# A change to a kernel

A Trainium2 kernel in Tile for eight cores. Each change is traced through the code before it is run; then its result is given, and at the end why.

## The inputs

From the reference program:

~~~python
D_MODEL = 1024
BATCH = 1
SEQ = 256
DEPTH = 2
MLA_HEADS = 6
MLA_NOPE = 64
MLA_ROPE = 32
MLA_V = 64
MLA_Q_RANK = 256
MLA_KV_RANK = 128
ATTN_Q_BLOCK = 128
RET_HEADS = 5
RET_DK = 64
RET_DV = 64
RET_CHUNK = 128
MOBA_HEADS = 5
MOBA_DH = 64
MOBA_BLOCK = 256
MOBA_TOPK = 3
MOBA_Q_CHUNK = 64
ROPE_THETA = 10000.0
LN_EPS = 1e-5
RMS_EPS = 1e-6
D_FF = 2816
N_EXPERTS = 8
TOP_K = 2
D_FF_EXPERT = 3584
DN_ALPHA = (2 * DEPTH) ** 0.25
DN_BETA = (8 * DEPTH) ** -0.25
W_MLA_OUT = MLA_HEADS * MLA_V
W_RET_OUT = RET_HEADS * RET_DV
W_MOBA_OUT = MOBA_HEADS * MOBA_DH
MIX_WIDTH = W_MLA_OUT + W_RET_OUT + W_MOBA_OUT
IN_SIZES = (MLA_Q_RANK, MLA_KV_RANK, MLA_ROPE,
            RET_HEADS * RET_DK, RET_HEADS * RET_DK, RET_HEADS * RET_DV, RET_HEADS * RET_DV,
            MOBA_HEADS * MOBA_DH, MOBA_HEADS * MOBA_DH, MOBA_HEADS * MOBA_DH)
D_IN = sum(IN_SIZES)
N_DENSE = (DEPTH + 1) // 2
N_MOE = DEPTH // 2
kernel_name = "hymba_mla_retnet_moba_deepnorm_moe"
~~~

The reference program's inputs, by name, type and shape, before any split over the cores:

~~~text
x: bfloat16 [1, 256, 1024]
ln_emb_g: bfloat16 [1024]
ln_emb_b: bfloat16 [1024]
w_in: bfloat16 [2, 1024, 2656]
q_norm_g: bfloat16 [2, 256]
kv_norm_g: bfloat16 [2, 128]
w_uq: bfloat16 [2, 256, 576]
w_ukv: bfloat16 [2, 128, 768]
beta_mla: bfloat16 [2, 384]
beta_moba: bfloat16 [2, 320]
w_o: bfloat16 [2, 1024, 1024]
ln1_g: bfloat16 [2, 1024]
ln1_b: bfloat16 [2, 1024]
ffn_w_gate: bfloat16 [1, 1024, 2816]
ffn_w_up: bfloat16 [1, 1024, 2816]
ffn_w_down: bfloat16 [1, 2816, 1024]
router: bfloat16 [1, 1024, 8]
exp_w_gate: bfloat16 [1, 8, 1024, 3584]
exp_w_up: bfloat16 [1, 8, 1024, 3584]
exp_w_down: bfloat16 [1, 8, 3584, 1024]
ln2_g: bfloat16 [2, 1024]
ln2_b: bfloat16 [2, 1024]
~~~

## The kernel

This version passes the check below. Parts that the changes do not touch are left out, as marked.

~~~python
import contextlib
import itertools
import math
import numpy as np
import ml_dtypes
import concourse.bass as bass
from concourse import mybir
BF = mybir.dt.bfloat16
F32 = mybir.dt.float32
HF = mybir.dt.float16
ET = mybir.EngineType
ACT = mybir.ActivationFunctionType
OP = mybir.AluOpType
AX = mybir.AxisListType
GR = [list(range(8))]
A8 = ("core_a", "core_b", "hbm")
ALPHA = 4.0 ** 0.25
NARM = 128
MISC = 16
def input_shard_spec():
    return {
        "w_o": (None, None, A8),
        "ffn_w_gate": (None, None, A8),
        "ffn_w_up": (None, None, A8),
        "ffn_w_down": (None, A8, None),
        "exp_w_gate": (None, ("core_a", "core_b"), None, "hbm"),
        "exp_w_up": (None, ("core_a", "core_b"), None, "hbm"),
        "exp_w_down": (None, ("core_a", "core_b"), "hbm", None),
    }
def kinds_of(r):
    return [["mla", "mla"], ["mla", "mla"], ["mla", "mla"], ["ret", "ret"], ["ret", "ret"],
            ["ret", "moba"], ["moba", "moba"], ["moba", "moba"]][r]
def head_ids(r):
    first = [0, 2, 4, 0, 2, None, 1, 3][r]
    return [4, 0] if r == 5 else [first, first + 1]
def rope_np(dim):
    pos = np.arange(256, dtype=np.float32)
    inv = (10000.0 ** (-np.arange(0, dim, 2, dtype=np.float32) / dim)).astype(np.float32)
    ang = pos[None, :] * inv[:, None]
    c, s = np.cos(ang), np.sin(ang)
    return np.concatenate([c, c], 0), np.concatenate([-s, s], 0)
def tables():
    f = np.zeros((8, 128, 512 + 768 + MISC), np.float32)
    b = np.zeros((8, 128, 128), np.float32)
    p = np.arange(128)
    q0, k0 = p[:, None], np.arange(128)[None, :]
    q1, k1 = 128 + p[:, None], np.arange(256)[None, :]
    for r in range(8):
        kinds, ids = kinds_of(r), head_ids(r)
        c, s = np.ones((128, 256), np.float32), np.zeros((128, 256), np.float32)
        if kinds[0] == "mla":
            cc, ss = rope_np(32)
            c, s = np.tile(cc, (4, 1)), np.tile(ss, (4, 1))
            for m in range(128):
                i = m % 32
                b[r, i if m < 64 else (i + 16) % 32, m] = 1.0
        else:
            cc, ss = rope_np(64)
            for h in range(2):
                if kinds[h] == "ret":
                    c[64 * h:64 * h + 64], s[64 * h:64 * h + 64] = cc, ss
            for m in range(128):
                b[r, (m // 64) * 64 + (m % 64 + 32) % 64, m] = 1.0
        f[r, :, 0:256], f[r, :, 256:512] = c, s
        for h in range(2):
            t = f[r, :, 512 + 384 * h:512 + 384 * h + 384]
            if kinds[h] == "ret":
                lg = math.log(1.0 - 2.0 ** (-5.0 - ids[h]))
                d = np.arange(256)[None, :] - p[:, None]
                t[:, 0:256] = np.where(d >= 0, np.exp(lg * np.maximum(d, 0)) * 0.125, 0.0)
                d = np.arange(128)[None, :] - p[:, None]
                t[:, 256:384] = np.where(d >= 0, np.exp(lg * np.maximum(d, 0)) * 0.125, 0.0)
            else:
                sl = 2.0 ** (-8.0 * (ids[h] + 1.0) / 5) if kinds[h] == "moba" else 0.0
                t[:, 0:128] = np.where(k0 <= q0, -sl * (q0 - k0), -1e30)
                t[:, 128:384] = np.where(k1 <= q1, -sl * (q1 - k1), -1e30)
        m = f[r, :, 1280:]
        m[:, 0], m[:, 1], m[:, 2] = 1e-6, 1e-5, 96e-6
    return f, b.astype(ml_dtypes.bfloat16)
def consts():
    p = np.arange(128)
    ident = np.eye(128, dtype=np.float32)
    o1024 = np.full((128, 128), 1.0 / 1024, np.float32)
    ones = np.ones((128, 128), np.float32)
    onesc = np.where(p[:, None] >= 64, 1.0, 0.0) * np.ones((128, 128))
    c = np.concatenate([ident, o1024, ones, onesc], 1).astype(np.float32)
    own = np.zeros((8, 128, 2, 8), np.float32)
    for r in range(8):
        for j in range(2):
            own[r, :, j, 2 * (r // 2) + j] = 1.0
    return c.astype(ml_dtypes.bfloat16), own
def kernel(tc, ins, outs):
    nc = tc.nc
    out = outs[0]
    pid = nc.partition_id()
    tabf_np, tabb_np = tables()
    cst_np, own_np = consts()
    tabf_d = nc.inline_tensor(tabf_np, name="tabf")
    tabb_d = nc.inline_tensor(tabb_np, name="tabb")
    cst_d = nc.inline_tensor(cst_np, name="cstb")
    own_d = nc.inline_tensor(own_np, name="ownm")
    V, S, T, G = nc.vector, nc.scalar, nc.tensor, nc.gpsimd
    const = tc.sbuf_pool(name="const", bufs=1)
    big = tc.sbuf_pool(name="big", bufs=1)
    work = tc.sbuf_pool(name="work", bufs=1)
    psum = tc.psum_pool(name="psum", bufs=8)
    with const as const, big as big, work as work, psum as psum, tc.manual_schedule(engines={ET.SP}):
        def bank(n=512):
            t = psum.tile([128, 512], F32, name="ps")
            return t
        tabf = const.tile([128, 1280 + MISC], F32, name="tabf")
        tabb = const.tile([128, 128], BF, name="tabb")
        cst = const.tile([128, 512], BF, name="cst")
        ownm = const.tile([128, 2, 8], F32, name="ownm")
        ident, o1024, ones, onesc = (cst[:, 128 * i:128 * i + 128] for i in range(4))
        C_, S_ = tabf[:, 0:256], tabf[:, 256:512]
        eps6, eps5, eps96 = (tabf[:, 1280 + i:1281 + i] for i in range(3))
        zero = const.tile([128, 1], F32, name="zero")
        V.memset(zero[:], 0.0)
        eps5c = const.tile([128, 1], F32, name="eps5c")
        V.memset(eps5c[:], 1e-5)
        S.preload_act_table(ACT.Sqrt)
        va = const.tile([16, 128], BF, name="va")
        vb = const.tile([128, 128], BF, name="vb")
        vecA = const.tile([128, 16], F32, name="vecA")
        vecs = const.tile([128, 128], F32, name="vecs")
        G.memset(vb[:], 1.0)
        wg_e = big.tile([128, 2, 8, 1792], BF, name="wg_e")
        wu_e = big.tile([128, 2, 8, 1792], BF, name="wu_e")
        xT = [work.tile([128, 8, 256], HF, name=f"xT{i}") for i in range(2)]
        gat = work.tile([128, 8, 256], HF, name="gat")
        wrt = const.tile([128, 8, 8], BF, name="wrt")
        early0 = tc.sbuf_pool(name="early0", bufs=1)
        early1 = tc.sbuf_pool(name="early1", bufs=1, side="right")
        eps_ = [early0.__enter__(), early1.__enter__()]
        ep = eps_[0]
        xem = tc.sbuf_pool(name="xem", bufs=1, side="right")
        xin = xem.__enter__().tile([128, 2, 1024], BF, name="xin")
        win = [eps_[l].tile([128, 8, 512], BF, name=f"win{l}") for l in range(2)]
        wos = work.tile([128, 10, 128], HF, name="wos")
        wo = [eps_[l].tile([128, 8, 128], BF, name=f"wo{l}") for l in range(2)]
        wuq = [eps_[l].tile([128, 2, 192], BF, name=f"wuq{l}") for l in range(2)]
        wukv = [eps_[l].tile([128, 256], BF, name=f"wukv{l}") for l in range(2)]
        fg = ep.tile([128, 8, 352], BF, name="fg")
        fu = ep.tile([128, 8, 352], BF, name="fu")
        fd = ep.tile([128, 3, 1024], BF, name="fd")
        nc.sync.dma_start(out=xin[:], in_=ins["x"][0].rearrange("(a p) f -> p a f", p=128))
        nc.scalar.dma_start(out=cst[:], in_=cst_d[:, :])
        nc.scalar.dma_start(out=va[0:8, :], in_=ins["ln_emb_g"][:].rearrange("(k f) -> k f", f=128))
        nc.scalar.dma_start(out=va[8:16, :], in_=ins["ln_emb_b"][:].rearrange("(k f) -> k f", f=128))
        G.dma_start(out=tabb[:], in_=tabb_d[bass.ds(pid, 1), :, :].rearrange("o p f -> (o p) f"))
        G.dma_start(out=tabf[:], in_=tabf_d[bass.ds(pid, 1), :, :].rearrange("o p f -> (o p) f"))
        G.dma_start(out=vb[96:100, :], in_=ins["q_norm_g"].rearrange("l (k f) -> (l k) f", f=128))
        G.dma_start(out=vb[100:102, :], in_=ins["kv_norm_g"][:, :])
        for l in range(2):
            G.dma_start(out=vb[80 + 8 * l:83 + 8 * l, :], in_=ins["beta_mla"][l].rearrange("(k f) -> k f", f=128))
            G.dma_start(out=vb[85 + 8 * l:86 + 8 * l, 64:128], in_=ins["beta_moba"][l:l + 1, 0:64])
            G.dma_start(out=vb[86 + 8 * l:88 + 8 * l, :], in_=ins["beta_moba"][l, 64:320].rearrange("(k f) -> k f", f=128))
        for i, n in enumerate(["ln1_g", "ln1_b", "ln2_g", "ln2_b"]):
            G.dma_start(out=vb[16 + 16 * i:32 + 16 * i, :], in_=ins[n].rearrange("l (k f) -> (l k) f", f=128))
        G.dma_start(out=ownm[:], in_=own_d[bass.ds(pid, 1), :, :, :].rearrange("o p j e -> (o p) j e"))
        G.dma_start(out=wrt[:], in_=ins["router"][0].rearrange("(k p) e -> p k e", p=128))
        def load_win(l):
            w = ins["w_in"][l].rearrange("(k p) c -> p k c", p=128)
            for arm in tc.SwitchCoreId([ET.SP], n=NARM):
                r = arm.logical % 8
                kinds, ids = kinds_of(r), head_ids(r)
                if kinds[0] == "mla":
                    nc.sync.dma_start(out=win[l][:, :, 0:416], in_=w[:, :, 0:416])
                    nc.sync.dma_start(out=wuq[l][:], in_=ins["w_uq"][l, :, 192 * r:192 * r + 192].rearrange("(k p) c -> p k c", p=128))
                    nc.sync.dma_start(out=wukv[l][:], in_=ins["w_ukv"][l, :, 256 * r:256 * r + 256])
                elif kinds == ["ret", "moba"]:
                    for c in range(3):
                        nc.sync.dma_start(out=win[l][:, :, 128 * c:128 * c + 64], in_=w[:, :, 416 + 320 * c + 256:416 + 320 * c + 320])
                        nc.sync.dma_start(out=win[l][:, :, 128 * c + 64:128 * c + 128], in_=w[:, :, 1696 + 320 * c:1696 + 320 * c + 64])
                    nc.sync.dma_start(out=win[l][:, :, 384:448], in_=w[:, :, 1376 + 256:1376 + 320])
                else:
                    base = (416 if kinds[0] == "ret" else 1696) + 64 * ids[0]
                    for c in range(4 if kinds[0] == "ret" else 3):
                        nc.sync.dma_start(out=win[l][:, :, 128 * c:128 * c + 128], in_=w[:, :, base + 320 * c:base + 320 * c + 128])
        def load_wo(l):
            nc.sync.dma_start(out=wo[l][:], in_=ins["w_o"][l].rearrange("(k p) c -> p k c", p=128))
        load_win(0)
# ... lines 184 to 189 left out
        load_wo(1)
        wd = {}
        def bulk_chunks():
            for e in range(2):
                for c in range(7):
                    sl = slice(256 * c, 256 * c + 256)
                    yield wg_e[:, e, :, sl], ins["exp_w_gate"][0, e, :, sl].rearrange("(k p) c -> p k c", p=128)
                    yield wu_e[:, e, :, sl], ins["exp_w_up"][0, e, :, sl].rearrange("(k p) c -> p k c", p=128)
                for c in range(7):
                    yield wd[e][:, 2 * c:2 * c + 2, :], ins["exp_w_down"][0, e, 256 * c:256 * c + 256, :].rearrange("(k p) c -> p k c", p=128)
        chunks = bulk_chunks()
        def release(n, after=None):
            for dst, src in itertools.islice(chunks, n):
                d = nc.sync.dma_start(out=dst, in_=src)
                if after is not None:
                    tc.add_manual_dep(d.ins, after.ins.name, mybir.DependencyInfo(mybir.DependencyClass.Sync, mybir.DependencyReason.DATA), reason="paced behind the exchange")
        release(2)
        with tc.sbuf_pool(name="emb", bufs=1, side="right") as em:
            pa = bank()
            T.matmul(pa[:, 0:16], va[:], ident[0:16, 0:16], start=True, stop=True)
            V.tensor_copy(vecA[:], pa[:, 0:16])
            xn = em.tile([128, 2, 1024], HF, name="xn")
            for a in range(2):
                st = em.tile([128, 2, 6], F32, name=f"st{a}")
                mv = em.tile([128, 2], F32, name=f"mv{a}")
                rs = em.tile([128, 1], F32, name=f"rs{a}")
# ... lines 216 to 234 left out
        V.tensor_copy(vecs[:], pv[:, 0:128])
        def prep_wo(l):
            w, w0 = wos, wo[l]
            bcol = vecs[:, 80 + 8 * l:88 + 8 * l]
            V.tensor_tensor(w[:, 0:8, :], w0[:], bcol.unsqueeze(2).broadcast_to([128, 8, 128]), OP.mult)
            V.memset(w[:, 8:10, :], 0.0)
            V.tensor_copy(w[0:64, 8, :], w[0:64, 5, :])
            V.tensor_copy(w[64:128, 9, :], w[64:128, 5, :])
        def allgather(dst, src):
            with tc.collective(replica_groups=GR, shared_outs=[dst[:]], sems=1) as cc:
                n = cc.remote_dma_broadcast_einops(dst[:], src[:], remote_sem=cc.sems[0], repeat="R p f -> S p R f")
                cc.wait_inc(cc.sems[0], n, acquire=[dst[:]])
        def alltoall(dst, src):
            with tc.collective(replica_groups=GR, shared_outs=[dst[:]], sems=1) as cc:
                n = cc.remote_dma_broadcast_einops(dst[:], src[:], remote_sem=cc.sems[0], rearrange="R p S f -> S p R f")
                cc.wait_inc(cc.sems[0], n, acquire=[dst[:]])
        def attention(l, x, oT, ap):
            W = win[l]
            uq = ap.tile([128, 2, 256], BF, name="uq")
            ukn = ap.tile([128, 128], BF, name="ukn")
            q = ap.tile([128, 256], HF, name="q")
            k = ap.tile([128, 256], HF, name="k")
            qr = ap.tile([128, 256], HF, name="qr")
            kr = ap.tile([128, 256], HF, name="kr")
            tA = ap.tile([128, 256], F32, name="tA")
            tB = ap.tile([128, 256], F32, name="tB")
            cq = ap.tile([128, 2, 256], HF, name="cq")
            ckv = ap.tile([128, 256], HF, name="ckv")
            sq = ap.tile([128, 3, 256], BF, name="sq")
            rkv = ap.tile([128, 256], F32, name="rkv")
            rt = ap.tile([128, 4], F32, name="rt")
            v = ap.tile([128, 2, 128], HF, name="v")
            z = ap.tile([128, 2, 384], F32, name="z")
            P = ap.tile([128, 2, 384], HF, name="P")
            PT = ap.tile([128, 2, 384], HF, name="PT")
            nm = ap.tile([128, 2, 2], F32, name="nm")
            sm = ap.tile([128, 2, 2], F32, name="sm")
            gs = ap.tile([128, 2, 128], F32, name="gs")
            on = ap.tile([128, 2, 128], F32, name="on")
            ob = ap.tile([128, 2, 128], HF, name="ob")
            bs = ap.tile([128, 2, 6], F32, name="bs")
            ba = ap.tile([128, 2, 2, 2], F32, name="ba")
            rg = ap.tile([128, 2, 2], F32, name="rg")
            def proj(ps, c0, c1):
                for kt in range(8):
                    T.matmul(ps, W[:, kt, c0:c1], x[:, kt, :], start=kt == 0, stop=kt == 7)
            def rope_rows(dst, n, plain, swapped):
                V.tensor_tensor(tA[0:n, :], plain, C_[0:n, :], OP.mult)
                V.tensor_tensor(tB[0:n, :], swapped, S_[0:n, :], OP.mult)
                V.tensor_tensor(dst, tA[0:n, :], tB[0:n, :], OP.add)
# ... lines 285 to 417 left out
        def mixer_out(l, x, oa, y, ap):
            w = wos
            sq = ap.tile([128, 6, 256], BF, name="osq")
            rA = ap.tile([128, 256], F32, name="rA")
            rC = ap.tile([128, 256], F32, name="rC")
            t1 = ap.tile([128, 256], F32, name="t1")
            t2 = ap.tile([128, 256], F32, name="t2")
            i0 = V.tensor_tensor(sq[:, 0:3, :], oa[:, 0:3, :], oa[:, 0:3, :], OP.mult)
            release(2, i0)
            S.activation(sq[:, 3:6, :], oa[:, 5:8, :], ACT.Square, bias=zero[:])
            pA, pB, pC, sA, sC = bank(), bank(), bank(), bank(), bank()
            for i in range(3):
                T.matmul(pA[:, 0:256], w[:, i, :], oa[:, i, :], start=i == 0, stop=i == 2)
            for i, (wi, oi) in enumerate(((3, 3), (4, 4), (8, 5))):
                T.matmul(pB[:, 0:256], w[:, wi, :], oa[:, oi, :], start=i == 0, stop=i == 2)
            for i, (wi, oi) in enumerate(((9, 5), (6, 6), (7, 7))):
                T.matmul(pC[:, 0:256], w[:, wi, :], oa[:, oi, :], start=i == 0, stop=i == 2)
            for i in range(3):
                T.matmul(sA[:, 0:256], ones, sq[:, i, :], start=i == 0, stop=i == 2)
            for i in range(3):
                T.matmul(sC[:, 0:256], ones if i else onesc, sq[:, 3 + i, :], start=i == 0, stop=i == 2)
            for p_, r_, n in ((sA, rA, 384), (sC, rC, 320)):
                S.activation(r_[:], p_[:, 0:256], ACT.Sqrt, bias=eps6, scale=1.0 / n)
                V.reciprocal(r_[:], r_[:])
            xo = x[:, bass.ds(pid, 1), :].rearrange("p o f -> p (o f)")
            V.scalar_tensor_tensor(t2[:], xo, ALPHA, pB[:, 0:256], OP.mult, OP.add)
            V.tensor_tensor(t1[:], pA[:, 0:256], rA[:], OP.mult)
            V.tensor_tensor(t2[:], t2[:], t1[:], OP.add)
            V.tensor_tensor(t1[:], pC[:, 0:256], rC[:], OP.mult)
            V.tensor_tensor(y[:], t2[:], t1[:], OP.add)
        def layernorm(ya, xo, gc, bc, ap, n=0):
            sq = ap.tile([128, 8, 256], BF, name="lsq")
            mb = ap.tile([128, 256], HF, name="lmb")
            rb = ap.tile([128, 256], HF, name="lrb")
            t = ap.tile([128, 256], F32, name="lt")
            xh = xo
            i0 = V.tensor_tensor(sq[:, 0:5, :], ya[:, 0:5, :], ya[:, 0:5, :], OP.mult)
            release(n, i0)
            S.activation(sq[:, 5:8, :], ya[:, 5:8, :], ACT.Square, bias=zero[:])
            pm, pq = bank(), bank()
            for kt in range(8):
                T.matmul(pm[:, 0:256], o1024, ya[:, kt, :], start=kt == 0, stop=kt == 7)
            for kt in range(8):
                T.matmul(pq[:, 0:256], o1024, sq[:, kt, :], start=kt == 0, stop=kt == 7)
            S.activation(t[:], pm[:, 0:256], ACT.Square, bias=zero[:])
            V.tensor_copy(mb[:], pm[:, 0:256])
            V.tensor_tensor(t[:], pq[:, 0:256], t[:], OP.subtract)
            S.activation(t[:], t[:], ACT.Sqrt, bias=eps5)
            with nc.allow_low_precision("fp16 keeps 11 bits of the reciprocal deviation") if hasattr(nc, "allow_low_precision") else contextlib.nullcontext():
                V.reciprocal(rb[:], t[:])
            for kt in range(8):
                V.tensor_tensor(xh[:, kt, :], ya[:, kt, :], mb[:], OP.subtract)
                V.tensor_tensor(xh[:, kt, :], xh[:, kt, :], rb[:], OP.mult)
                S.activation(xo[:, kt, :], xh[:, kt, :], ACT.Identity, bias=vecs[:, bc + kt:bc + kt + 1], scale=vecs[:, gc + kt:gc + kt + 1])
        def ffn_hidden(x, wg, wu, widths, hT, gate, ap):
            c = 0
            for i, n in enumerate(widths):
                pg, pu = bank(), bank()
                for kt in range(8):
                    T.matmul(pg[0:n, 0:256], wg(kt, c, n), x[:, kt, :], start=kt == 0, stop=kt == 7)
                for kt in range(8):
                    T.matmul(pu[0:n, 0:256], wu(kt, c, n), x[:, kt, :], start=kt == 0, stop=kt == 7)
                s = ap.tile([128, 256], F32, name=f"fs{i % 2}")
                S.activation(s[0:n, :], pg[0:n, 0:256], ACT.Silu, bias=zero[0:n, :])
                if gate is not None:
                    V.tensor_tensor(s[0:n, :], s[0:n, :], gate, OP.mult)
                V.tensor_tensor(hT(i)[0:n, :], s[0:n, :], pu[0:n, 0:256], OP.mult)
                c += n
        def ffn_down(terms, part):
            for ct in range(8):
                if ct % 2 == 0:
                    pd = bank()
                dst = pd[:, (ct % 2) * 256:(ct % 2) * 256 + 256]
                for i, (w, h) in enumerate(terms):
                    T.matmul(dst, w(ct), h, start=i == 0, stop=i == len(terms) - 1)
                (S.copy if ct % 2 else V.tensor_copy)(part[:, ct, :], dst)
        def combine(x, rcv, y):
            ps = bank()
            for r_ in range(8):
                T.matmul(ps[:, 0:256], ident, rcv[:, r_, :], start=r_ == 0, stop=r_ == 7)
            xo = x[:, bass.ds(pid, 1), :].rearrange("p o f -> p (o f)")
            V.scalar_tensor_tensor(y[:], xo, ALPHA, ps[:, 0:256], OP.mult, OP.add)
        def mixer(l, x, xo):
            with tc.sbuf_pool(name=f"at{l}", bufs=1, side="right") as ap:
                oT = ap.tile([128, 256], HF, name="oT")
                prep_wo(l)
                attention(l, x, oT, ap)
                allgather(gat, oT)
            with tc.sbuf_pool(name=f"mx{l}", bufs=1, side="right") as ap:
                y = ap.tile([128, 256], HF, name="y")
                mixer_out(l, x, gat, y, ap)
                ya = ap.tile([128, 8, 256], HF, name="ya")
                allgather(ya, y)
                layernorm(ya, xo, 16 + 8 * l, 32 + 8 * l, ap, 5 if l == 0 else 100 if 1 in wd else 0)
        mixer(0, xT[0], xT[1])
        y = work.tile([128, 256], HF, name="yf")
        with tc.sbuf_pool(name="ff", bufs=1, side="right") as ap:
            h = ap.tile([128, 3, 256], BF, name="h")
            part = ap.tile([128, 8, 256], HF, name="part")
            ffn_hidden(xT[1], lambda kt, c, n: fg[:, kt, c:c + n], lambda kt, c, n: fu[:, kt, c:c + n], [128, 128, 96], lambda i: h[:, i, :], None, ap)
            ns = [128, 128, 96]
            ffn_down([(lambda ct, i=i: fd[0:ns[i], i, 128 * ct:128 * ct + 128], h[0:ns[i], i, :]) for i in range(3)], part)
            alltoall(gat, part)
            combine(xT[1], gat, y)
        with tc.sbuf_pool(name="ff2", bufs=1, side="right") as ap:
            ya = ap.tile([128, 8, 256], HF, name="ya")
            allgather(ya, y)
            layernorm(ya, xT[0], 48, 64, ap, 5)
        early0.__exit__(None, None, None)
        mid = tc.sbuf_pool(name="mid", bufs=1)
        wd_e0 = mid.__enter__().tile([128, 14, 1024], BF, name="wd_e0")
        wd[0] = wd_e0
        mixer(1, xT[0], xT[1])
        early1.__exit__(None, None, None)
        with tc.sbuf_pool(name="late", bufs=1, side="right") as lp:
            x = xT[1]
            wd_e1 = lp.tile([128, 14, 1024], BF, name="wd_e1")
            wd[1] = wd_e1
            gt = lp.tile([128, 2, 2], BF, name="gt")
            with tc.sbuf_pool(name="rt", bufs=1, side="right") as ap:
                pl = bank()
                for b in range(2):
                    for kt in range(8):
                        T.matmul(pl[:, 8 * b:8 * b + 8], x[:, kt, 128 * b:128 * b + 128], wrt[:, kt, :], start=kt == 0, stop=kt == 7)
                lg = ap.tile([128, 2, 8], F32, name="lg")
                m8 = ap.tile([128, 2, 8], F32, name="m8")
                w8 = ap.tile([128, 2, 8], F32, name="w8")
                k8 = ap.tile([128, 2, 8], F32, name="k8")
                s1 = ap.tile([128, 2], F32, name="s1")
                g2 = ap.tile([128, 2, 2], F32, name="g2")
                V.tensor_copy(lg[:], pl[:, 0:16].rearrange("p (b e) -> p b e", b=2))
                release(100)
                for b in range(2):
                    V.max(m8[:, b, :], lg[:, b, :])
                    V.tensor_scalar(k8[:, b, :], lg[:, b, :], m8[:, b, 1:2], None, OP.is_ge)
                    V.tensor_scalar(w8[:, b, :], lg[:, b, :], m8[:, b, 0:1], None, OP.subtract)
                S.activation(w8[:], w8[:], ACT.Exp, bias=zero[:])
                V.tensor_tensor(w8[:], w8[:], k8[:], OP.mult)
                V.tensor_reduce(s1[:], w8[:], AX.X, OP.add)
                V.reciprocal(s1[:], s1[:])
                for j in range(2):
                    V.tensor_tensor(k8[:], w8[:], ownm[:, j:j + 1, :].broadcast_to([128, 2, 8]), OP.mult)
                    V.tensor_reduce(g2[:, :, j], k8[:], AX.X, OP.add)
                V.tensor_tensor(gt[:], g2[:], s1[:].unsqueeze(2).broadcast_to([128, 2, 2]), OP.mult)
            part = xT[0]
            with tc.sbuf_pool(name="ex", bufs=1, side="right") as ap:
                hs = [ap.tile([128, 14, 256], BF, name=f"he{j}") for j in range(2)]
                gb = ap.tile([128, 2, 256], BF, name="gb")
                pg = bank()
                for j in range(2):
                    for b in range(2):
                        T.matmul(pg[:, 256 * j + 128 * b:256 * j + 128 * b + 128], gt[:, b, j:j + 1].broadcast_to([128, 128]), ident, start=True, stop=True)
                V.tensor_copy(gb[:], pg[:, :].rearrange("p (j t) -> p j t", j=2))
                for j in range(2):
                    ffn_hidden(x, lambda kt, c, n: wg_e[:, j, kt, c:c + n], lambda kt, c, n: wu_e[:, j, kt, c:c + n], [128] * 14, lambda i: hs[j][:, i, :], gb[:, j, :], ap)
                terms = [(lambda ct, i=i: wd_e0[:, i, 128 * ct:128 * ct + 128], hs[0][:, i, :]) for i in range(14)]
                terms += [(lambda ct, i=i: wd_e1[:, i, 128 * ct:128 * ct + 128], hs[1][:, i, :]) for i in range(14)]
                ffn_down(terms, part)
            alltoall(gat, part)
            combine(x, gat, y)
            with tc.sbuf_pool(name="fin", bufs=1, side="right") as ap:
                ya = ap.tile([128, 8, 256], HF, name="ya")
                allgather(ya, y)
                layernorm(ya, xT[0], 56, 72, ap)
                ot = ap.tile([128, 2, 1024], BF, name="ot")
                for a in range(2):
                    for kt in range(8):
                        if kt % 4 == 0:
                            pt = bank()
                        T.matmul(pt[:, (kt % 4) * 128:(kt % 4) * 128 + 128], xT[0][:, kt, 128 * a:128 * a + 128], ident, start=True, stop=True)
                        if kt % 4 == 3:
                            (S.copy if kt > 4 else V.tensor_copy)(ot[:, a, 128 * (kt - 3):128 * kt + 128], pt[:])
                    nc.sync.dma_start(out=out[0, 128 * a:128 * a + 128, :], in_=ot[:, a, :])
        mid.__exit__(None, None, None)
~~~

## The check

Each version is built for the chip and then run in the instruction-level simulator with its race detector on. The run must end, and the outputs must be finite and agree with the reference within bounds. A version can fail by a data race, a semaphore race, a deadlock, NaN or inf, wrong values, a read of memory that it has not written, or a refusal by the build. The simulator fills memory that was never written with NaN and refuses most reads of bytes that still belong to an earlier tile. Tile gives a tile its slot at its first write; tiles of one tag take their slots in the order in which the code first writes them, while other ready work may be reordered; a deadlock over slots is found when the kernel is built. The race detector takes semaphore waits and drains, with what follows from them, as order. Queue order serves between TensorE's matmuls and transposes, except in the row-tile case below; on another engine it does not order a compute instruction's write after an earlier compute instruction's read, whatever the distance. It also counts as data races, when nothing orders them, two engines on one PSUM bank and 32-partition quadrant, reads included; two matmuls from different row tiles of one tiling mode into one bank and quadrant; and two Pool instructions in which different Q7 cores both read or both write the same 16 partitions, the cores being counted from each operand's start partition. A wait on an engine's compute instruction covers its earlier compute instructions. Most reads of SBUF or PSUM bytes last written under another tensor's name are refused, padding included.

## Change 1, to the kernel above

~~~diff
--- before.py
+++ after.py
@@ -75,7 +75,7 @@
                 t[:, 0:128] = np.where(k0 <= q0, -sl * (q0 - k0), -1e30)
                 t[:, 128:384] = np.where(k1 <= q1, -sl * (q1 - k1), -1e30)
         m = f[r, :, 1280:]
-        m[:, 0], m[:, 1], m[:, 2] = 1e-6, 1e-5, 96e-6
+        m[:, 0], m[:, 1], m[:, 2], m[:, 3] = 1e-6, 1e-5, 96e-6, 1e-5 / (ALPHA * ALPHA)
     return f, b.astype(ml_dtypes.bfloat16)
 def consts():
     p = np.arange(128)
@@ -83,38 +83,46 @@
     o1024 = np.full((128, 128), 1.0 / 1024, np.float32)
     ones = np.ones((128, 128), np.float32)
     onesc = np.where(p[:, None] >= 64, 1.0, 0.0) * np.ones((128, 128))
-    c = np.concatenate([ident, o1024, ones, onesc], 1).astype(np.float32)
-    own = np.zeros((8, 128, 2, 8), np.float32)
-    for r in range(8):
-        for j in range(2):
-            own[r, :, j, 2 * (r // 2) + j] = 1.0
-    return c.astype(ml_dtypes.bfloat16), own
+    triu = np.where(p[:, None] < p[None, :], 1.0, 0.0)
+    iota1 = np.tile(np.arange(1, 257, dtype=np.float32), (128, 1))
+    i32 = np.arange(32)
+    summ = [np.where(((p[:, None] % 16) * 2 + b) == i32[None, :], 1.0, 0.0) for b in range(2)]
+    c = np.concatenate([ident, o1024, ones, onesc, triu, iota1] + summ, 1).astype(np.float32)
+    m4 = np.where((p[:, None] % 32) == (p[None, :] % 32), 0.25, 0.0).astype(np.float32)
+    return c.astype(ml_dtypes.bfloat16), m4
 def kernel(tc, ins, outs):
     nc = tc.nc
     out = outs[0]
     pid = nc.partition_id()
     tabf_np, tabb_np = tables()
-    cst_np, own_np = consts()
+    cst_np, m4_np = consts()
     tabf_d = nc.inline_tensor(tabf_np, name="tabf")
     tabb_d = nc.inline_tensor(tabb_np, name="tabb")
     cst_d = nc.inline_tensor(cst_np, name="cstb")
-    own_d = nc.inline_tensor(own_np, name="ownm")
+    m4_d = nc.inline_tensor(m4_np, name="m4")
     V, S, T, G = nc.vector, nc.scalar, nc.tensor, nc.gpsimd
     const = tc.sbuf_pool(name="const", bufs=1)
     big = tc.sbuf_pool(name="big", bufs=1)
     work = tc.sbuf_pool(name="work", bufs=1)
-    psum = tc.psum_pool(name="psum", bufs=8)
+    psum = tc.psum_pool(name="psum", bufs=4)
     with const as const, big as big, work as work, psum as psum, tc.manual_schedule(engines={ET.SP}):
-        def bank(n=512):
-            t = psum.tile([128, 512], F32, name="ps")
+        extra_cm = tc.psum_pool(name="psx", bufs=4)
+        pools = [psum, extra_cm.__enter__()]
+        turn = itertools.count()
+        def bank():
+            t = pools[next(turn) % len(pools)].tile([128, 512], F32, name="ps")
             return t
         tabf = const.tile([128, 1280 + MISC], F32, name="tabf")
         tabb = const.tile([128, 128], BF, name="tabb")
-        cst = const.tile([128, 512], BF, name="cst")
-        ownm = const.tile([128, 2, 8], F32, name="ownm")
-        ident, o1024, ones, onesc = (cst[:, 128 * i:128 * i + 128] for i in range(4))
+        cst = const.tile([128, 960], BF, name="cst")
+        m4 = const.tile([128, 128], F32, name="m4")
+        g4 = const.tile([128, 2, 256], BF, name="g4")
+        b4 = const.tile([128, 2, 256], BF, name="b4")
+        ident, o1024, ones, onesc, triu = (cst[:, 128 * i:128 * i + 128] for i in range(5))
+        iota1 = cst[:, 640:896]
+        summ = [cst[:, 896 + 32 * b:928 + 32 * b] for b in range(2)]
         C_, S_ = tabf[:, 0:256], tabf[:, 256:512]
-        eps6, eps5, eps96 = (tabf[:, 1280 + i:1281 + i] for i in range(3))
+        eps6, eps5, eps96, epsa = (tabf[:, 1280 + i:1281 + i] for i in range(4))
         zero = const.tile([128, 1], F32, name="zero")
         V.memset(zero[:], 0.0)
         eps5c = const.tile([128, 1], F32, name="eps5c")
@@ -129,7 +137,7 @@
         wu_e = big.tile([128, 2, 8, 1792], BF, name="wu_e")
         xT = [work.tile([128, 8, 256], HF, name=f"xT{i}") for i in range(2)]
         gat = work.tile([128, 8, 256], HF, name="gat")
-        wrt = const.tile([128, 8, 8], BF, name="wrt")
+        wrt = const.tile([128, 8, 10], BF, name="wrt")
         early0 = tc.sbuf_pool(name="early0", bufs=1)
         early1 = tc.sbuf_pool(name="early1", bufs=1, side="right")
         eps_ = [early0.__enter__(), early1.__enter__()]
@@ -158,8 +166,13 @@
             G.dma_start(out=vb[86 + 8 * l:88 + 8 * l, :], in_=ins["beta_moba"][l, 64:320].rearrange("(k f) -> k f", f=128))
         for i, n in enumerate(["ln1_g", "ln1_b", "ln2_g", "ln2_b"]):
             G.dma_start(out=vb[16 + 16 * i:32 + 16 * i, :], in_=ins[n].rearrange("l (k f) -> (l k) f", f=128))
-        G.dma_start(out=ownm[:], in_=own_d[bass.ds(pid, 1), :, :, :].rearrange("o p j e -> (o p) j e"))
-        G.dma_start(out=wrt[:], in_=ins["router"][0].rearrange("(k p) e -> p k e", p=128))
+        for l in range(2):
+            for c in range(4):
+                G.dma_start(out=g4[32 * c:32 * c + 32, l, :], in_=ins["ln2_g"][l:l + 1, 256 * c:256 * c + 256].broadcast_to([32, 256]))
+                G.dma_start(out=b4[32 * c:32 * c + 32, l, :], in_=ins["ln2_b"][l:l + 1, 256 * c:256 * c + 256].broadcast_to([32, 256]))
+        G.dma_start(out=m4[:], in_=m4_d[:, :])
+        G.dma_start(out=wrt[:, :, 0:2], in_=ins["router"][0, :, bass.ds((pid // 2) * 2, 2)].rearrange("(k p) e -> p k e", p=128))
+        G.dma_start(out=wrt[:, :, 2:10], in_=ins["router"][0].rearrange("(k p) e -> p k e", p=128))
         def load_win(l):
             w = ins["w_in"][l].rearrange("(k p) c -> p k c", p=128)
             for arm in tc.SwitchCoreId([ET.SP], n=NARM):
@@ -484,19 +497,46 @@
                 V.tensor_tensor(hT(i)[0:n, :], s[0:n, :], pu[0:n, 0:256], OP.mult)
                 c += n
         def ffn_down(terms, part):
-            for ct in range(8):
-                if ct % 2 == 0:
+            for b in range(2):
+                for h in range(2):
                     pd = bank()
-                dst = pd[:, (ct % 2) * 256:(ct % 2) * 256 + 256]
-                for i, (w, h) in enumerate(terms):
-                    T.matmul(dst, w(ct), h, start=i == 0, stop=i == len(terms) - 1)
-                (S.copy if ct % 2 else V.tensor_copy)(part[:, ct, :], dst)
-        def combine(x, rcv, y):
-            ps = bank()
-            for r_ in range(8):
-                T.matmul(ps[:, 0:256], ident, rcv[:, r_, :], start=r_ == 0, stop=r_ == 7)
-            xo = x[:, bass.ds(pid, 1), :].rearrange("p o f -> p (o f)")
-            V.scalar_tensor_tensor(y[:], xo, ALPHA, ps[:, 0:256], OP.mult, OP.add)
+                    for i, (hh, w) in enumerate(terms):
+                        T.matmul(pd[:], hh(b), w(h), start=i == 0, stop=i == len(terms) - 1)
+                    if h:
+                        S.activation(part[:, b, 512 * h:512 * h + 512], pd[:], ACT.Copy, scale=1.0 / ALPHA)
+                    else:
+                        V.tensor_scalar(part[:, b, 512 * h:512 * h + 512], pd[:], 1.0 / ALPHA, None, OP.mult)
+        def reduce_ln(l, x, part, res, ap):
+            yp = bank()
+            xo = ap.tile([128, 8, 32], HF, name="xown")
+            V.tensor_copy(xo[:], x[:, :, bass.ds(pid * 32, 32)])
+            for c in range(4):
+                for k in range(2):
+                    T.matmul(yp[32 * c:32 * c + 32, 128 * k:128 * k + 128], xo[:, 2 * c + k, :], ident, start=k == 0, stop=False, skip_group_check=True)
+            rcv = gat[:].rearrange("p a b -> p (a b)").rearrange("p (b f) -> p b f", b=2)
+            with tc.collective(replica_groups=GR, shared_outs=[gat[:]], sems=1) as cc:
+                n = cc.remote_dma_broadcast_einops(rcv, part, remote_sem=cc.sems[0], rearrange="R (S p) b f -> S (R p) b f")
+                cc.wait_inc(cc.sems[0], n, acquire=[gat[:]])
+            for c in range(4):
+                for b in range(2):
+                    T.matmul(yp[32 * c:32 * c + 32, 0:256], summ[b], rcv[:, b, 256 * c:256 * c + 256], start=False, stop=b == 1, skip_group_check=True)
+            st = ap.tile([128, 6], F32, name="rst")
+            mv = ap.tile([128, 2], F32, name="rmv")
+            m2 = ap.tile([128, 2], F32, name="rm2")
+            t = ap.tile([128, 256], F32, name="rt_")
+            V.bn_stats(st[:], yp[:, 0:256])
+            V.bn_aggr(mv[:], st[:])
+            V.scalar_tensor_tensor(mv[:, 1:2], mv[:, 0:1], mv[:, 0:1], mv[:, 1:2], OP.mult, OP.add)
+            pm = bank()
+            T.matmul(pm[:, 0:2], m4[:], mv[:], start=True, stop=True)
+            V.tensor_copy(m2[:], pm[:, 0:2])
+            V.tensor_tensor(mv[:, 0:1], m2[:, 0:1], m2[:, 0:1], OP.mult)
+            V.tensor_tensor(mv[:, 1:2], m2[:, 1:2], mv[:, 0:1], OP.subtract)
+            S.activation(mv[:, 1:2], mv[:, 1:2], ACT.Sqrt, bias=epsa)
+            V.reciprocal(mv[:, 1:2], mv[:, 1:2])
+            V.tensor_scalar(t[:], yp[:, 0:256], m2[:, 0:1], mv[:, 1:2], OP.subtract, OP.mult)
+            V.tensor_tensor(t[:], t[:], g4[:, l, :], OP.mult)
+            V.tensor_tensor(res[:], t[:], b4[:, l, :], OP.add)
         def mixer(l, x, xo):
             with tc.sbuf_pool(name=f"at{l}", bufs=1, side="right") as ap:
                 oT = ap.tile([128, 256], HF, name="oT")
@@ -508,84 +548,153 @@
                 mixer_out(l, x, gat, y, ap)
                 ya = ap.tile([128, 8, 256], HF, name="ya")
                 allgather(ya, y)
-                layernorm(ya, xo, 16 + 8 * l, 32 + 8 * l, ap, 5 if l == 0 else 100 if 1 in wd else 0)
+                layernorm(ya, xo, 16 + 8 * l, 32 + 8 * l, ap, 5 if l == 0 else 0)
         mixer(0, xT[0], xT[1])
-        y = work.tile([128, 256], HF, name="yf")
         with tc.sbuf_pool(name="ff", bufs=1, side="right") as ap:
             h = ap.tile([128, 3, 256], BF, name="h")
-            part = ap.tile([128, 8, 256], HF, name="part")
+            part = ap.tile([128, 2, 1024], HF, name="part")
             ffn_hidden(xT[1], lambda kt, c, n: fg[:, kt, c:c + n], lambda kt, c, n: fu[:, kt, c:c + n], [128, 128, 96], lambda i: h[:, i, :], None, ap)
             ns = [128, 128, 96]
-            ffn_down([(lambda ct, i=i: fd[0:ns[i], i, 128 * ct:128 * ct + 128], h[0:ns[i], i, :]) for i in range(3)], part)
-            alltoall(gat, part)
-            combine(xT[1], gat, y)
-        with tc.sbuf_pool(name="ff2", bufs=1, side="right") as ap:
-            ya = ap.tile([128, 8, 256], HF, name="ya")
-            allgather(ya, y)
-            layernorm(ya, xT[0], 48, 64, ap, 5)
+            ffn_down([(lambda b, i=i: h[0:ns[i], i, b::2], lambda hf, i=i: fd[0:ns[i], i, 512 * hf:512 * hf + 512]) for i in range(3)], part)
+            res = ap.tile([128, 256], HF, name="res")
+            xsh = ap.tile([128, 8, 32], HF, name="xsh")
+            reduce_ln(0, xT[1], part[:], res, ap)
+            pt = bank()
+            for k in range(2):
+                T.matmul(pt[:, 128 * k:128 * k + 128], res[:, 128 * k:128 * k + 128], ident, start=True, stop=True)
+            i0 = V.tensor_copy(xsh[:].rearrange("p (c k) t -> p k c t", k=2), pt[:, 0:256].rearrange("p (k c t) -> p k c t", k=2, c=4))
+            xd = xT[0][:].rearrange("p k (r t) -> p k r t", r=8)
+            with tc.collective(replica_groups=GR, shared_outs=[xT[0][:]], sems=1) as cc:
+                n = cc.remote_dma_broadcast_einops(xd, xsh[:], remote_sem=cc.sems[0], repeat="R p k t -> S p k R t")
+                cc.wait_inc(cc.sems[0], n, acquire=[xT[0][:]])
         early0.__exit__(None, None, None)
         mid = tc.sbuf_pool(name="mid", bufs=1)
         wd_e0 = mid.__enter__().tile([128, 14, 1024], BF, name="wd_e0")
         wd[0] = wd_e0
         mixer(1, xT[0], xT[1])
         early1.__exit__(None, None, None)
-        with tc.sbuf_pool(name="late", bufs=1, side="right") as lp:
-            x = xT[1]
-            wd_e1 = lp.tile([128, 14, 1024], BF, name="wd_e1")
-            wd[1] = wd_e1
-            gt = lp.tile([128, 2, 2], BF, name="gt")
-            with tc.sbuf_pool(name="rt", bufs=1, side="right") as ap:
-                pl = bank()
+        extra_cm.__exit__(None, None, None)
+        pools.pop()
+        x = xT[1]
+        wd[1] = wg_e[:, 0, :, :].rearrange("p k c -> p (k c)").rearrange("p (a b) -> p a b", a=14)
+        with tc.psum_pool(name="gup", bufs=1) as gup, tc.sbuf_pool(name="moe", bufs=1, side="right") as mp:
+            gu = [gup.tile([128, 512], F32, name=f"gu{i}") for i in range(4)]
+            for g in gu:
+                V.memset(g[:], 0.0)
+            xtok = mp.tile([128, 2, 1024], HF, name="xtok")
+            lg = mp.tile([128, 2, 10], F32, name="lg")
+            m8 = mp.tile([128, 2, 8], F32, name="m8")
+            mk = mp.tile([128, 2, 2], BF, name="mk")
+            hs = mp.tile([128, 2, 1], F32, name="hs")
+            gd = mp.tile([128, 2, 2], F32, name="gd")
+            pm = mp.tile([128, 2, 2], F32, name="pm")
+            ci = mp.tile([128, 2], mybir.dt.int32, name="ci")
+            sel = mp.tile([128, 2, 2, 256], BF, name="sel")
+            selg = mp.tile([128, 2, 2, 256], HF, name="selg")
+            selT = mp.tile([128, 2, 2, 256], HF, name="selT")
+            xe = [mp.tile([128, 8, 256], BF, name=f"xe{j}") for j in range(2)]
+            hb = [mp.tile([128, 14, 256], BF, name=f"hb{j}") for j in range(2)]
+            yT = mp.tile([128, 8, 256], HF, name="yT")
+            ys = [mp.tile([128, 2, 1024], HF, name=f"ys{j}") for j in range(2)]
+            G.memset(yT[:], 0.0)
+            pl = bank()
+            for b in range(2):
+                for kt in range(8):
+                    r0 = T.matmul(pl[:, 16 * b:16 * b + 10], x[:, kt, b::2], wrt[:, kt, :], start=kt == 0, stop=kt == 7)
+            release(100, r0)
+            V.tensor_copy(lg[:], pl[:, 0:32].rearrange("p (b e) -> p b e", b=2)[:, :, 0:10])
+            for b in range(2):
+                V.max(m8[:, b, :], lg[:, b, 2:10])
+            V.tensor_tensor(mk[:], lg[:, :, 0:2], m8[:, :, 1:2].broadcast_to([128, 2, 2]), OP.is_ge)
+            pc = bank()
+            T.matmul(pc[:, 0:2], triu, mk[:, 0, :], start=True, stop=True)
+            T.matmul(pc[:, 2:4], triu, mk[:, 1, :], start=True, stop=False)
+            T.matmul(pc[:, 2:4], ones, mk[:, 0, :], start=False, stop=True)
+            T.matmul(pc[:, 4:6], ones, mk[:, 0, :], start=True, stop=False)
+            T.matmul(pc[:, 4:6], ones, mk[:, 1, :], start=False, stop=True)
+            V.tensor_scalar(ci[:], pc[:, 4:6], 1.0, None, OP.max)
+            V.scalar_tensor_tensor(pm[:], pc[:, 0:4].rearrange("p (b j) -> p b j", b=2), 1.0, mk[:], OP.add, OP.mult)
+            for j in range(2):
                 for b in range(2):
-                    for kt in range(8):
-                        T.matmul(pl[:, 8 * b:8 * b + 8], x[:, kt, 128 * b:128 * b + 128], wrt[:, kt, :], start=kt == 0, stop=kt == 7)
-                lg = ap.tile([128, 2, 8], F32, name="lg")
-                m8 = ap.tile([128, 2, 8], F32, name="m8")
-                w8 = ap.tile([128, 2, 8], F32, name="w8")
-                k8 = ap.tile([128, 2, 8], F32, name="k8")
-                s1 = ap.tile([128, 2], F32, name="s1")
-                g2 = ap.tile([128, 2, 2], F32, name="g2")
-                V.tensor_copy(lg[:], pl[:, 0:16].rearrange("p (b e) -> p b e", b=2))
-                release(100)
-                for b in range(2):
-                    V.max(m8[:, b, :], lg[:, b, :])
-                    V.tensor_scalar(k8[:, b, :], lg[:, b, :], m8[:, b, 1:2], None, OP.is_ge)
-                    V.tensor_scalar(w8[:, b, :], lg[:, b, :], m8[:, b, 0:1], None, OP.subtract)
-                S.activation(w8[:], w8[:], ACT.Exp, bias=zero[:])
-                V.tensor_tensor(w8[:], w8[:], k8[:], OP.mult)
-                V.tensor_reduce(s1[:], w8[:], AX.X, OP.add)
-                V.reciprocal(s1[:], s1[:])
+                    V.tensor_scalar(sel[:, b, j, :], iota1, pm[:, b, j:j + 1], None, OP.is_equal)
+            regs = {}
+            for eng in (T, S, V):
                 for j in range(2):
-                    V.tensor_tensor(k8[:], w8[:], ownm[:, j:j + 1, :].broadcast_to([128, 2, 8]), OP.mult)
-                    V.tensor_reduce(g2[:, :, j], k8[:], AX.X, OP.add)
-                V.tensor_tensor(gt[:], g2[:], s1[:].unsqueeze(2).broadcast_to([128, 2, 2]), OP.mult)
-            part = xT[0]
-            with tc.sbuf_pool(name="ex", bufs=1, side="right") as ap:
-                hs = [ap.tile([128, 14, 256], BF, name=f"he{j}") for j in range(2)]
-                gb = ap.tile([128, 2, 256], BF, name="gb")
-                pg = bank()
+                    n = eng.value_load(ci[0:1, j:j + 1], min_val=1, max_val=256)
+                    sr = eng.shape_register(j)
+                    eng.move_shape([sr], [[(1, n)]])
+                    regs[eng, j] = sr
+            for a in range(2):
+                for hf in range(2):
+                    pt = bank()
+                    for k in range(4):
+                        T.matmul(pt[:, 128 * k:128 * k + 128], x[:, 4 * hf + k, a::2], ident, start=True, stop=True)
+                    (S.copy if hf else V.tensor_copy)(xtok[:, a, 512 * hf:512 * hf + 512], pt[:])
+            V.tensor_tensor(hs[:], m8[:, :, 0:1], m8[:, :, 1:2], OP.add)
+            V.scalar_tensor_tensor(gd[:], hs[:].broadcast_to([128, 2, 2]), -0.5, lg[:, :, 0:2], OP.mult, OP.add)
+            S.activation(gd[:], gd[:], ACT.Tanh, bias=zero[:])
+            V.scalar_tensor_tensor(gd[:], gd[:], 1.0, mk[:], OP.add, OP.mult)
+            def dyn(ap_, eng, j):
+                return ap_.shape_from_register(regs[eng, j])
+            def gather(j):
+                for kt in range(8):
+                    if kt % 2 == 0:
+                        pg = bank()
+                    reg = pg[:, 256 * (kt % 2):256 * (kt % 2) + 256]
+                    for b in range(2):
+                        T.matmul(dyn(reg, T, j), xtok[:, b, 128 * kt:128 * kt + 128], dyn(sel[:, b, j, :], T, j), start=b == 0, stop=b == 1)
+                    if kt % 2:
+                        S.activation(dyn(xe[j][:, kt, :], S, j), dyn(reg, S, j), ACT.Copy)
+                    else:
+                        V.tensor_copy(dyn(xe[j][:, kt, :], V, j), dyn(reg, V, j))
+            def gate_up(j):
+                for i in range(14):
+                    g = gu[i % 4]
+                    for (w, c0) in ((wg_e, 0), (wu_e, 256)):
+                        for kt in range(8):
+                            T.matmul(dyn(g[:, c0:c0 + 256], T, j), w[:, j, kt, 128 * i:128 * i + 128], dyn(xe[j][:, kt, :], T, j), start=kt == 0, stop=kt == 7)
+                    s = mp.tile([128, 256], F32, name=f"es{i % 2}")
+                    S.activation(s[:], g[:, 0:256], ACT.Silu, bias=zero[:])
+                    V.tensor_tensor(hb[j][:, i, :], s[:], g[:, 256:512], OP.mult)
+            def down(j):
+                for ct in range(8):
+                    if ct % 2 == 0:
+                        pg = bank()
+                    reg = pg[:, 256 * (ct % 2):256 * (ct % 2) + 256]
+                    for i in range(14):
+                        T.matmul(dyn(reg, T, j), wd[j][:, i, 128 * ct:128 * ct + 128], dyn(hb[j][:, i, :], T, j), start=i == 0, stop=i == 13)
+                    if ct % 2:
+                        S.activation(dyn(yT[:, ct, :], S, j), dyn(reg, S, j), ACT.Copy)
+                    else:
+                        V.tensor_copy(dyn(yT[:, ct, :], V, j), dyn(reg, V, j))
+                for hf in range(2):
+                    for sb in range(2):
+                        pt = bank()
+                        for k in range(4):
+                            T.matmul(pt[:, 128 * k:128 * k + 128], yT[:, 4 * hf + k, 128 * sb:128 * sb + 128], ident, start=True, stop=True)
+                        (S.copy if sb else V.tensor_copy)(ys[j][:, sb, 512 * hf:512 * hf + 512], pt[:])
+            def sel_t():
                 for j in range(2):
+                    pt = bank()
                     for b in range(2):
-                        T.matmul(pg[:, 256 * j + 128 * b:256 * j + 128 * b + 128], gt[:, b, j:j + 1].broadcast_to([128, 128]), ident, start=True, stop=True)
-                V.tensor_copy(gb[:], pg[:, :].rearrange("p (j t) -> p j t", j=2))
-                for j in range(2):
-                    ffn_hidden(x, lambda kt, c, n: wg_e[:, j, kt, c:c + n], lambda kt, c, n: wu_e[:, j, kt, c:c + n], [128] * 14, lambda i: hs[j][:, i, :], gb[:, j, :], ap)
-                terms = [(lambda ct, i=i: wd_e0[:, i, 128 * ct:128 * ct + 128], hs[0][:, i, :]) for i in range(14)]
-                terms += [(lambda ct, i=i: wd_e1[:, i, 128 * ct:128 * ct + 128], hs[1][:, i, :]) for i in range(14)]
-                ffn_down(terms, part)
-            alltoall(gat, part)
-            combine(x, gat, y)
-            with tc.sbuf_pool(name="fin", bufs=1, side="right") as ap:
-                ya = ap.tile([128, 8, 256], HF, name="ya")
-                allgather(ya, y)
-                layernorm(ya, xT[0], 56, 72, ap)
-                ot = ap.tile([128, 2, 1024], BF, name="ot")
-                for a in range(2):
-                    for kt in range(8):
-                        if kt % 4 == 0:
-                            pt = bank()
-                        T.matmul(pt[:, (kt % 4) * 128:(kt % 4) * 128 + 128], xT[0][:, kt, 128 * a:128 * a + 128], ident, start=True, stop=True)
-                        if kt % 4 == 3:
-                            (S.copy if kt > 4 else V.tensor_copy)(ot[:, a, 128 * (kt - 3):128 * kt + 128], pt[:])
-                    nc.sync.dma_start(out=out[0, 128 * a:128 * a + 128, :], in_=ot[:, a, :])
+                        V.tensor_scalar(selg[:, b, j, :], sel[:, b, j, :], gd[:, b, j:j + 1], 0.5, OP.mult, OP.mult)
+                        for sb in range(2):
+                            T.matmul(pt[:, 256 * sb + 128 * b:256 * sb + 128 * b + 128], selg[:, b, j, 128 * sb:128 * sb + 128], ident, start=True, stop=True)
+                    V.tensor_copy(selT[:, j, :, :], pt[:].rearrange("p (s t) -> p s t", s=2))
+            gather(0)
+            gate_up(0)
+            gather(1)
+            sel_t()
+            down(0)
+            gate_up(1)
+            down(1)
+            part = xT[0][:].rearrange("p a b -> p (a b)").rearrange("p (b f) -> p b f", b=2)
+            ffn_down([(lambda b, j=j, sb=sb: selT[:, j, sb, 128 * b:128 * b + 128], lambda hf, j=j, sb=sb: ys[j][:, sb, 512 * hf:512 * hf + 512]) for j in range(2) for sb in range(2)], part)
+            res = mp.tile([128, 256], BF, name="resf")
+            reduce_ln(1, x, xT[0][:].rearrange("p a b -> p (a b)").rearrange("p (b f) -> p b f", b=2), res, mp)
+            ot = mp.tile([128, 8, 256], BF, name="ot")
+            allgather(ot, res)
+            od = out[0].rearrange("(r t) f -> t r f", r=8)
+            for c in range(4):
+                (nc.sync if c % 2 else nc.scalar).dma_start(out=od[:, :, 256 * c:256 * c + 256], in_=ot[32 * c:32 * c + 32, :, :])
         mid.__exit__(None, None, None)
~~~

### Trace

1. The diff in order.
 - `tables`: column 3 of the misc block becomes 1e-5/ALPHA² (`epsa`).
 - `consts`: `cst` grows to 960 columns (`triu`, `iota1`, `summ`). `m4` replaces `ownm`.
 - PSUM: `psum` has 4 bufs, new `psx` has 4, and `bank()` alternates between them.
 - New const tiles `m4`, `g4`, `b4`. `wrt` becomes [128,8,10], loaded by G DMAs.
 - `ffn_down` becomes token-major. `combine` and the second layernorm become `reduce_ln`, with `yp` kept open across an exchange.
 - Mixer 1 passes n=0. `yf` is gone, and the dense block gathers into `xT[0]`.
 - Pool `late` with `wd_e1` is gone. `wd[1]` is a view of `wg_e[:, 0]`.
 - `psx` closes and `gup` opens with 4 banks. Pool `moe` holds everything sparse.
 - The output is written by four DMAs from `ot`.

2. PSUM count. First phase: 4 + 4 = 8 banks. Later `extra_cm.__exit__` and `pools.pop()` leave 4, and `gup` adds gu0..gu3, making 8. Turn values modulo 1 then always choose `psum`. The bank budget holds.

3. Does the open group in `yp` lose its bits? For c=0, k=0 starts on partitions 0-31 and clears that bank and quadrant. k=1 has start=False on columns 128-255, whose bits are clear, so it overwrites. c=3 uses partitions 96-127, a separate quadrant. The `summ` matmuls, start=False, then find the bits set on columns 0-255 and add. This matches the has_written rule in the Trainium skill's PSUM page. No later group starts in that bank before `bn_stats` reads it.

4. Do the tokens line up? `b::2` puts token 2p+b on partition p. Core S receives partitions 16S..16S+15, thus tokens 32S..32S+31. Row 16R+q of `rcv` goes to column 2q+b through `summ`. `xo` takes columns pid*32 onward. For q=0 and b=0 the row is 0; for q=15 and b=1 it is 31. They agree. Scaling by 1/ALPHA with eps/ALPHA² leaves the normalised result unchanged. `m4` averages four rows at 0.25 each, with E[x²] formed first.

5. Unwritten bytes. `gu` is cleared by V before partial matmuls, and Silu reads all 256 columns. `yT` is cleared by G before partial copies, and the transposes read it whole. `xe` columns past n are read only under the same n. `lg` reads columns 0-9 and 16-25 of `pl`, although `pl[:, 0:32]` is named first; the slice `[:, :, 0:10]` limits the read. These close.

6. Chunk schedule. Per expert: 14 gate/up chunks and 7 down chunks, 42 in all. Printed releases before `wd[0]` exists: 2, then 2 + 5 in mixer 0, making 9. Index 14 is the first to need `wd[0]`, so the lazy lookup is safe. Mixer 1 adds 2, making 11. `release(100, r0)` takes indices 11..41.

7. Indices 35..41 write `wd[1]`, that is `wg_e[:, 0]`: 8 × 1792 = 14336 elements = 14 × 1024. Does any read of expert 0's gate weights come earlier? `release(100, r0)` is traced right after the router matmuls. `gate_up(0)`, which reads `w[:, 0, kt, ...]` of `wg_e`, is traced much later. The dependency tracker orders by program order, so these reads follow the seven DMAs. Expert 0's gate product therefore uses expert 1's down weights. The accesses are ordered, so there is no race, but the values would be finite and wrong.

8. Space was removed (28672 of `wd_e1`) and much added, so the peak is formed in bytes per partition. The Trainium skill's SBUF page gives 224 KiB active less 16 KiB of descriptor scratch, 212992 bytes.
 Before, in `ex`: const about 7808 (5184+256+1024+64+32+32+256+256+64+512+128); big 2 × 57344 = 114688; work 8192+4096+2560+512 = 15360; wd_e0 28672; wd_e1 and gt 28704; hs 14336, gb 1024, fs 2048. The total is 212640, which fits with 352 to spare and agrees with the limit.

9. After, in `moe`:
 - const: 5184+256+1920+512+1024+1024+32+32+256+256+64+512+160 = 11232.
 - big 114688, work 14848, mid 28672. Subtotal 169440.
 - moe: xtok 4096; small tiles about 320; sel, selg and selT 6144; xe 8192; hb 14336; yT 4096; ys 8192; es0 and es1 2048; xown 512; rst, rmv, rm2 96; rt_ 1024; resf 512; ot 4096. Sum 53664.
 The total is 223104, about 10 KB above 212992.

10. Can tags or sides shrink that? Every name in `moe` is a distinct tag with bufs=1, apart from es0/es1, which are already counted as two. `mp` is also passed to `reduce_ln`, so its tiles add there. No pool closes inside the block. Even without `ot`, `resf` and the `reduce_ln` tiles (6240), 216864 is left, still above the limit. `big`, `work` and `mid` stay open until the end, and `wd_e0`, `wg_e`, `wu_e` and `gat` are still used. Both early pools are closed by then, and the sum excludes them.

11. Remaining places. `mv` and `m4` are both F32 in one matmul. The bf16 and fp16 pairings are all two-byte. GpSimd touches only SBUF in its memset. The final `od` has tokens on partitions with contiguous 256-element runs. `allgather(ot, res)` is BF on both sides. None adds an earlier failure.

12. Weighing. Two faults stand. Overwriting expert 0's gate weights is certain on every schedule and would give finite wrong values. The `moe` block's need of 223104 bytes against 212992 would stop the kernel before it runs, so it is met first. It rests on the pool reserving each tag and on the 16 KiB scratch being held back, with which the earlier peak of 212640 agrees. The forecast is a build refusal for lack of SBUF, with wrong values behind it if the space were granted.

Verdict before the run: the build refuses it (chance of passing: 3 in 100).

### Result

The version was refused by the build.

~~~text
ValueError: Not enough space for pool "moe" with 52.40625 kb per partition, max_allocated=0 in MemoryType.SB. There was 42.375 kb per partition left
Pool allocated at kernel.py:630
~~~

## Trying a fix

Steps 8 to 10 found this: step 9's 53664 bytes are the message's 52.40625 kb exactly, against 42.375 kb (43392) left. A repair must free 10272 bytes in `moe` or in the pools still open. `xe` and `hb` can each be shared by both experts, freeing 4096 and 7168. Step 7's overwrite of `wg_e` is mended too.

~~~diff
--- before.py
+++ after.py
@@ -209,5 +209,5 @@
                     yield wg_e[:, e, :, sl], ins["exp_w_gate"][0, e, :, sl].rearrange("(k p) c -> p k c", p=128)
                     yield wu_e[:, e, :, sl], ins["exp_w_up"][0, e, :, sl].rearrange("(k p) c -> p k c", p=128)
-                for c in range(7):
+                for c in range(7 if e == 0 else 0):
                     yield wd[e][:, 2 * c:2 * c + 2, :], ins["exp_w_down"][0, e, 256 * c:256 * c + 256, :].rearrange("(k p) c -> p k c", p=128)
         chunks = bulk_chunks()
@@ -593,6 +593,6 @@
             selg = mp.tile([128, 2, 2, 256], HF, name="selg")
             selT = mp.tile([128, 2, 2, 256], HF, name="selT")
-            xe = [mp.tile([128, 8, 256], BF, name=f"xe{j}") for j in range(2)]
-            hb = [mp.tile([128, 14, 256], BF, name=f"hb{j}") for j in range(2)]
+            xe = [mp.tile([128, 8, 256], BF, name="xe")] * 2
+            hb = [mp.tile([128, 14, 256], BF, name="hb")] * 2
             yT = mp.tile([128, 8, 256], HF, name="yT")
             ys = [mp.tile([128, 2, 1024], HF, name=f"ys{j}") for j in range(2)]
@@ -684,4 +684,6 @@
             gather(0)
             gate_up(0)
+            for c in range(7):
+                nc.sync.dma_start(out=wd[1][:, 2 * c:2 * c + 2, :], in_=ins["exp_w_down"][0, 1, 256 * c:256 * c + 256, :].rearrange("(k p) c -> p k c", p=128))
             gather(1)
             sel_t()
~~~

`moe` falls to 42400 bytes, 992 below the 43392 left. `gather(1)` follows the last read of `xe` in `gate_up(0)`, and `gate_up(1)` follows `down(0)`, so Tile orders both reuses. The seven down chunks of expert 1 now follow `gate_up(0)` in the code and wait for its reads of `wg_e`. The risk is a fault the refusal hid, most likely in the register-shaped operands or the exchange of `reduce_ln`. A pass is somewhat more likely than not. Chance of passing: 62 in 100.

The patched version passed the check.

The run confirms that `moe` with 42400 bytes builds and that the reuse of `xe` and `hb` gives right values; it was not run on a chip. The patch cures the fault. It gives up the separate buffers, so `gather(1)` must wait for `gate_up(0)` and `gate_up(1)` for `down(0)`. `ys` could not be shared in the same way, since the last `ffn_down` reads both `ys[0]` and `ys[1]`. The hunks that move the seven chunks were not tested alone.

## Why change 1 failed

The deciding rule is the message's: a pool must fit in what the pools still open leave per partition, and under `bufs=1` each tag in it (here each name) placed without `offset=` takes its own bytes. Before the change the router's tiles sat in `rt`, which closed before `ex` opened, so the two never added up.

A second rule concerns the view `wd[1]`: Tile orders accesses to the same bytes by their order in the code. A load traced before the reads of the old contents goes first, and the reads get the new bytes without any race. Before the change `wd_e1` had bytes of its own.

On a chip. The build refuses this version, so no program exists and nothing reaches a chip.

The trace in hindsight. The forecast was right. Step 9 decided it: its pool sum is the message's figure exactly. One figure is off. Step 8 claims "352 to spare" under 212992, and with step 9's subtotal of 169440 that limit leaves 43552; the message gives 43392, so 160 bytes are not accounted for by the printed tiles. It does not alter the finding. The second fault, step 7's overwrite of expert 0's gate weights by `release(100, r0)`, was never run, since the build refused first. The patched version loads those seven chunks after `gate_up(0)` and passes, which agrees with step 7 but does not test it alone.

To carry over. When a change drops one big buffer but adds a pool of many separately named `bufs=1` tiles, add that pool in bytes, including tiles made by helpers given the same pool, against what the still open pools leave. Also check when a weight buffer reused as a view is last read.
